# Attention mixer schedule: score look-ahead carried across head groups, and projection/down quarters placed by explicit needs

A Trainium2 kernel in raw Bass, reviewed for correctness before it was run.

## The reference

~~~python
import math
import jax, jax.numpy as jnp
from jax import lax
import numpy as np
D_MODEL = 1024
BATCH = 1
SEQ = 512
DEPTH = 2
HEAD_DIM = 64
SWA_Q_HEADS = 8
SWA_KV_HEADS = 2
SWA_GROUP = SWA_Q_HEADS // SWA_KV_HEADS
SWA_WINDOW = 128
MOBA_HEADS = 8
MOBA_BLOCK = 256
MOBA_TOPK = 3
MOBA_Q_CHUNK = 128
HGRN_HEADS = 8
HGRN_DK = D_MODEL // HGRN_HEADS
HGRN_DV = D_MODEL // HGRN_HEADS
HGRN_WIDTH = HGRN_HEADS * HGRN_DK
HGRN_CHUNK = 64
D_FF = 2816
N_EVEN = (DEPTH + 1) // 2
N_ODD = DEPTH // 2
DEEPNORM_ALPHA = (2 * DEPTH) ** 0.25
DEEPNORM_BETA = (8 * DEPTH) ** -0.25
FFN_RES_WEIGHT = 0.5
LN_EPS = 1e-5
RMS_EPS = 1e-6
ATTN_SCALE = HEAD_DIM ** -0.5
SWA_Q_W = SWA_Q_HEADS * HEAD_DIM
SWA_KV_W = SWA_KV_HEADS * HEAD_DIM
MOBA_W = MOBA_HEADS * HEAD_DIM
EVEN_SPLITS = (SWA_Q_W, SWA_Q_W + SWA_KV_W, SWA_Q_W + 2 * SWA_KV_W,
               SWA_Q_W + 2 * SWA_KV_W + MOBA_W, SWA_Q_W + 2 * SWA_KV_W + 2 * MOBA_W)
EVEN_IN_WIDTH = SWA_Q_W + 2 * SWA_KV_W + 3 * MOBA_W
EVEN_OUT_WIDTH = SWA_Q_W + MOBA_W
kernel_name = "hybrid_swa_moba_hgrn2_deepnorm_macaron"
def layer_norm(x, g, b):
    xf = x.astype(jnp.float32)
    mu = jnp.mean(xf, axis=-1, keepdims=True)
    var = jnp.mean(jnp.square(xf - mu), axis=-1, keepdims=True)
    return ((xf - mu) * lax.rsqrt(var + LN_EPS) * g.astype(jnp.float32) + b.astype(jnp.float32)).astype(x.dtype)
def rms_norm(x, g):
    xf = x.astype(jnp.float32)
    return xf * lax.rsqrt(jnp.mean(jnp.square(xf), axis=-1, keepdims=True) + RMS_EPS) * g.astype(jnp.float32)
def swiglu(x, w1, w3, w2):
    return (jax.nn.silu(x @ w1) * (x @ w3)) @ w2
def alibi_slopes(n):
    return 2.0 ** (-8.0 * jnp.arange(1, n + 1, dtype=jnp.float32) / n)
def swa_sink_attention(q, k, v, sinks, slopes):
    B, S = q.shape[0], q.shape[1]
    W = SWA_WINDOW
    nb = S // W
    f32 = jnp.float32
    qb = q.reshape(B, nb, W, SWA_KV_HEADS, SWA_GROUP, HEAD_DIM).astype(f32)
    kb = k.reshape(B, nb, W, SWA_KV_HEADS, HEAD_DIM).astype(f32)
    vb = v.reshape(B, nb, W, SWA_KV_HEADS, HEAD_DIM).astype(f32)
    pad = ((0, 0), (1, 0), (0, 0), (0, 0), (0, 0))
    kk = jnp.concatenate([jnp.pad(kb, pad)[:, :-1], kb], axis=2)
    vv = jnp.concatenate([jnp.pad(vb, pad)[:, :-1], vb], axis=2)
    scores = jnp.einsum('bnqhgd,bnkhd->bnhgqk', qb, kk) * ATTN_SCALE
    qi = jnp.arange(W)[:, None]
    kj = jnp.arange(2 * W)[None, :]
    dist = qi + W - kj
    band = (dist >= 0) & (dist < W)
    not_before_start = (jnp.arange(nb)[:, None, None] > 0) | (kj[None] >= W)
    valid = band[None] & not_before_start
    logits = scores - slopes.astype(f32)[:, :, None, None] * dist.astype(f32)
    logits = jnp.where(valid[None, :, None, None], logits, -jnp.inf)
    sink = sinks.astype(f32)[None, None, :, :, None, None]
    m = jnp.maximum(jnp.max(logits, axis=-1, keepdims=True), sink)
    p = jnp.exp(logits - m)
    denom = jnp.sum(p, axis=-1, keepdims=True) + jnp.exp(sink - m)
    o = jnp.einsum('bnhgqk,bnkhd->bnqhgd', p / denom, vv)
    return o.reshape(B, S, SWA_KV_HEADS * SWA_GROUP * HEAD_DIM)
def moba_attention(q, k, v, slopes):
    B, S, H, Dh = q.shape
    f32 = jnp.float32
    Sp = -(-S // MOBA_BLOCK) * MOBA_BLOCK
    pad = ((0, 0), (0, Sp - S), (0, 0), (0, 0))
    q = jnp.pad(q, pad)
    k = jnp.pad(k, pad)
    v = jnp.pad(v, pad)
    nb = Sp // MOBA_BLOCK
    nq = Sp // MOBA_Q_CHUNK
    Q = MOBA_Q_CHUNK
    K = min(MOBA_TOPK, nb)
    qh = jnp.transpose(q, (0, 2, 1, 3)).astype(f32)
    kb = jnp.transpose(k, (0, 2, 1, 3)).astype(f32).reshape(B, H, nb, MOBA_BLOCK, Dh)
    vb = jnp.transpose(v, (0, 2, 1, 3)).astype(f32).reshape(B, H, nb, MOBA_BLOCK, Dh)
    kmean = jnp.mean(kb, axis=3)
    q_chunks = qh.reshape(B, H, nq, Q, Dh).transpose(2, 0, 1, 3, 4)
    bidx = jnp.arange(B)[:, None, None, None]
    hidx = jnp.arange(H)[None, :, None, None]
    blk_pos = jnp.arange(MOBA_BLOCK)
    slope = slopes.astype(f32)[None, :, None, None]
    def one_chunk(args):
        c, qc = args
        t = c * Q + jnp.arange(Q)
        own = (c * Q) // MOBA_BLOCK
        gate = jnp.einsum('bhqd,bhnd->bhqn', qc, kmean)
        gate = jnp.where(jnp.arange(nb) < own, gate, -jnp.inf)
        top_val, top_idx = lax.top_k(gate, K)
        sel_ok = top_val > -jnp.inf
        kg = kb[bidx, hidx, top_idx]
        vg = vb[bidx, hidx, top_idx]
        s_sel = jnp.einsum('bhqd,bhqjkd->bhqjk', qc, kg) * ATTN_SCALE
        pos_sel = top_idx[..., None] * MOBA_BLOCK + blk_pos
        d_sel = (t[None, None, :, None, None] - pos_sel).astype(f32)
        s_sel = jnp.where(sel_ok[..., None], s_sel - slope[..., None] * d_sel, -jnp.inf)
        k_own = lax.dynamic_index_in_dim(kb, own, axis=2, keepdims=False)
        v_own = lax.dynamic_index_in_dim(vb, own, axis=2, keepdims=False)
        s_own = jnp.einsum('bhqd,bhkd->bhqk', qc, k_own) * ATTN_SCALE
        d_own = t[:, None] - (own * MOBA_BLOCK + blk_pos)[None, :]
        s_own = jnp.where(d_own >= 0, s_own - slope * d_own.astype(f32), -jnp.inf)
        n_sel = K * MOBA_BLOCK
        logits = jnp.concatenate([s_sel.reshape(B, H, Q, n_sel), s_own], axis=-1)
        p = jax.nn.softmax(logits, axis=-1)
        p_sel = p[..., :n_sel].reshape(B, H, Q, K, MOBA_BLOCK)
        p_own = p[..., n_sel:]
        return (jnp.einsum('bhqjk,bhqjkd->bhqd', p_sel, vg)
                + jnp.einsum('bhqk,bhkd->bhqd', p_own, v_own))
    out = lax.map(one_chunk, (jnp.arange(nq), q_chunks))
    out = out.transpose(1, 0, 3, 2, 4).reshape(B, Sp, H * Dh)
    return out[:, :S]
def hybrid_attention(x, w_in, sinks, w_out):
    B, S, _ = x.shape
    proj = x @ w_in
    qa, ka, va, qb, kb, vb = jnp.split(proj, EVEN_SPLITS, axis=-1)
    slopes = alibi_slopes(SWA_Q_HEADS + MOBA_HEADS)
    oa = swa_sink_attention(
        qa.reshape(B, S, SWA_KV_HEADS, SWA_GROUP, HEAD_DIM),
        ka.reshape(B, S, SWA_KV_HEADS, HEAD_DIM),
        va.reshape(B, S, SWA_KV_HEADS, HEAD_DIM),
        sinks.reshape(SWA_KV_HEADS, SWA_GROUP),
        slopes[:SWA_Q_HEADS].reshape(SWA_KV_HEADS, SWA_GROUP))
    ob = moba_attention(
        qb.reshape(B, S, MOBA_HEADS, HEAD_DIM),
        kb.reshape(B, S, MOBA_HEADS, HEAD_DIM),
        vb.reshape(B, S, MOBA_HEADS, HEAD_DIM),
        slopes[SWA_Q_HEADS:])
    o = jnp.concatenate([oa, ob], axis=-1).astype(x.dtype)
    return o @ w_out
def hgrn2(x, w_in, norm_g, w_out, lb):
    B, S, _ = x.shape
    f32 = jnp.float32
    proj = x @ w_in
    q, f, i, g = jnp.split(proj, 4, axis=-1)
    ff = f.astype(f32)
    lbf = lb.astype(f32)
    log_f = jnp.logaddexp(jnp.log(lbf), jnp.log1p(-lbf) + jax.nn.log_sigmoid(ff))
    k = (1.0 - lbf) * jax.nn.sigmoid(-ff)
    q = jax.nn.silu(q.astype(f32))
    v = i.astype(f32)
    nc = S // HGRN_CHUNK
    C = HGRN_CHUNK
    def to_chunks(a, dim):
        return a.reshape(B, nc, C, HGRN_HEADS, dim).transpose(1, 0, 3, 2, 4)
    qs, ks, gs = to_chunks(q, HGRN_DK), to_chunks(k, HGRN_DK), to_chunks(log_f, HGRN_DK)
    vs = to_chunks(v, HGRN_DV)
    causal = jnp.tril(jnp.ones((C, C), dtype=bool))
    def step(state, inp):
        qc, kc, vc, gc = inp
        b = jnp.cumsum(gc, axis=2)
        o_inter = jnp.einsum('bhtk,bhkv->bhtv', qc * jnp.exp(b), state)
        diff = b[:, :, :, None, :] - b[:, :, None, :, :]
        decay = jnp.exp(jnp.where(causal[:, :, None], diff, -jnp.inf))
        a = jnp.einsum('bhtk,bhsk,bhtsk->bhts', qc, kc, decay)
        o_intra = jnp.einsum('bhts,bhsv->bhtv', a, vc)
        b_last = b[:, :, -1:, :]
        new_state = (jnp.exp(b_last[:, :, 0, :])[..., None] * state
                     + jnp.einsum('bhsk,bhsv->bhkv', kc * jnp.exp(b_last - b), vc))
        return new_state, o_inter + o_intra
    state0 = jnp.zeros((B, HGRN_HEADS, HGRN_DK, HGRN_DV), f32)
    _, o = lax.scan(step, state0, (qs, ks, vs, gs))
    o = o.transpose(1, 0, 3, 2, 4).reshape(B, S, HGRN_HEADS, HGRN_DV)
    o = rms_norm(o, norm_g).reshape(B, S, HGRN_WIDTH) * jax.nn.silu(g.astype(f32))
    return o.astype(x.dtype) @ w_out
def setup_inputs(seed: int = 0) -> dict:
    key = jax.random.key(seed)
    ks = jax.random.split(key, 13)
    f32 = jnp.float32
    def nrm(k, shape, scale):
        return jax.random.normal(k, shape, f32) * scale
    return {
        "x": nrm(ks[0], (BATCH, SEQ, D_MODEL), 1.0),
        "ffn_w1": nrm(ks[1], (DEPTH, 2, D_MODEL, D_FF), D_MODEL ** -0.5),
        "ffn_w3": nrm(ks[2], (DEPTH, 2, D_MODEL, D_FF), D_MODEL ** -0.5),
        "ffn_w2": nrm(ks[3], (DEPTH, 2, D_FF, D_MODEL), D_FF ** -0.5 * DEEPNORM_BETA),
        "ln_g": 1.0 + nrm(ks[4], (DEPTH, 3, D_MODEL), 0.02),
        "ln_b": nrm(ks[5], (DEPTH, 3, D_MODEL), 0.02),
        "attn_w_in": nrm(ks[6], (N_EVEN, D_MODEL, EVEN_IN_WIDTH), D_MODEL ** -0.5),
        "attn_sinks": nrm(ks[7], (N_EVEN, SWA_Q_HEADS), 1.0),
        "attn_w_out": nrm(ks[8], (N_EVEN, EVEN_OUT_WIDTH, D_MODEL), EVEN_OUT_WIDTH ** -0.5 * DEEPNORM_BETA),
        "hgrn_w_in": nrm(ks[9], (N_ODD, D_MODEL, 4 * HGRN_WIDTH), D_MODEL ** -0.5),
        "hgrn_norm_g": 1.0 + nrm(ks[10], (N_ODD, HGRN_DV), 0.02),
        "hgrn_w_out": nrm(ks[11], (N_ODD, HGRN_WIDTH, D_MODEL), HGRN_WIDTH ** -0.5 * DEEPNORM_BETA),
        "hgrn_lower_bounds": nrm(ks[12], (DEPTH, HGRN_WIDTH), 0.1),
    }
def reference(x, ffn_w1, ffn_w3, ffn_w2, ln_g, ln_b, attn_w_in, attn_sinks, attn_w_out,
              hgrn_w_in, hgrn_norm_g, hgrn_w_out, hgrn_lower_bounds):
    lbs = jnp.cumsum(jax.nn.softmax(hgrn_lower_bounds.astype(jnp.float32), axis=0), axis=0)
    lbs = lbs - lbs[0:1]
    for l in range(DEPTH):
        j = l // 2
        h = swiglu(x, ffn_w1[l, 0], ffn_w3[l, 0], ffn_w2[l, 0])
        x = layer_norm(DEEPNORM_ALPHA * x + FFN_RES_WEIGHT * h, ln_g[l, 0], ln_b[l, 0])
        if l % 2 == 0:
            h = hybrid_attention(x, attn_w_in[j], attn_sinks[j], attn_w_out[j])
        else:
            h = hgrn2(x, hgrn_w_in[j], hgrn_norm_g[j], hgrn_w_out[j], lbs[l])
        x = layer_norm(DEEPNORM_ALPHA * x + h, ln_g[l, 1], ln_b[l, 1])
        h = swiglu(x, ffn_w1[l, 1], ffn_w3[l, 1], ffn_w2[l, 1])
        x = layer_norm(DEEPNORM_ALPHA * x + FFN_RES_WEIGHT * h, ln_g[l, 2], ln_b[l, 2])
    return x
_drawn_inputs = setup_inputs
def setup_inputs(seed=0):
    import zlib
    import numpy as np
    out = dict(_drawn_inputs(seed))
    spreads = {}
    factors = {'attn_sinks': 8.0, 'hgrn_norm_g': 23.349, 'hgrn_lower_bounds': 8.0}
    for name, (base, spread) in spreads.items():
        noise = np.random.default_rng([zlib.crc32(name.encode()), seed]).standard_normal(out[name].shape)
        drawn = base * np.exp(spread * noise) if base else spread * noise
        out[name] = __import__('jax').numpy.asarray(drawn.astype(out[name].dtype))
    for name, factor in factors.items():
        out[name] = (out[name] * factor).astype(out[name].dtype)
    return out
~~~

## The kernel before

This version passed the check below.

Parts that the change does not touch are left out, as marked.

~~~python
import numpy as np
import concourse.bass as bass
from concourse import mybir
from contextlib import ExitStack
F32 = mybir.dt.float32
F32R = mybir.dt.float32r
I32 = mybir.dt.int32
ALU = mybir.AluOpType
ACT = mybir.ActivationFunctionType
AX = mybir.AxisListType
P = 128
D = 1024
T = 512
DFF = 2816
NT = T // P
DC = D // P
GW = 256
NG = DFF // GW
SLAB = 2048
RING = 3
HALF = D // 2
ALPHA = 4.0 ** 0.25
LN_EPS = 1e-5 / (ALPHA * ALPHA)
RMS_EPS = 1e-6
LEVELS = [1, 2, 4, 8, 16, 32, 64]
MASK_STEPS = 1 + 2 * len(LEVELS)
TABLE_STEPS = 4 * 3 + 4 * 2
BLOCKS = 18
ARENA = 15360
FREE_AT_START = 4
HD = 64
SCALE = HD ** -0.5
SLOPES = [2.0 ** (-8.0 * (i + 1) / 16) for i in range(16)]
WINDOW = 128
FAR = 1.0e30
CH = 128
PHASES = [("ffn", (0, 0), (0, 0), 0.5), ("attn", 0, (0, 1), 1.0), ("ffn", (0, 1), (0, 2), 0.5),
          ("ffn", (1, 0), (1, 0), 0.5), ("hgrn", 0, (1, 1), 1.0), ("ffn", (1, 1), (1, 2), 0.5)]
SIZES = {"ffn": (3 * NG, NG), "attn": (13, 4), "hgrn": (20, 4)}
def layout(phases):
    out, s, k = [], 0, 0
    for ph in phases:
        out.append((s, k))
        s += SIZES[ph[0]][0]
        k += SIZES[ph[0]][1]
    return out, s
HGRN_PART = {"q": 0, "f": 1, "v": 2, "g": 3}
MIXER_SLABS = {
    "attn": ([("kv", 0), ("q", 0)],
             [[("q", 1), ("kb", 2)], [("q", 2), ("down", 0)],
              [("vb", 2), ("kb", 3), ("q", 3), ("down", 1)], [("vb", 3), ("down", 2)]]),
    "hgrn": ([("f", 0), ("q", 0)],
             [[("v", 0), ("g", 0), ("f", 1), ("q", 1), ("g", 1)], [("v", 1), ("down", 0), ("f", 2), ("q", 2), ("g", 2)],
              [("v", 2), ("f", 3), ("q", 3), ("down", 1)], [("v", 3), ("g", 3), ("down", 2)]]),
}
UNITS = [0, 4, 8, 16, 24]
def mixer_slabs(kind):
    first, between = MIXER_SLABS[kind]
    return first + [x for names in between for x in names] + [("down", 3)]
def blocks_until(kind, name, group):
    slabs = mixer_slabs(kind)
    return 2 * sum(x[0] != "down" for x in slabs[:slabs.index((name, group)) + 1])
def mixer_schedule(kind):
    steps, at = [], 2
    for g in range(4):
        fill = []
        for name, _ in MIXER_SLABS[kind][1][g]:
            fill += [("quarter", at, c) for c in range(4)]
            at += 1
        own = []
        if kind == "attn":
            a, b = UNITS[g], UNITS[g + 1]
            if g == 0:
                own += [("scores", 0), ("scores", 1)]
            if g >= 2:
                steps += fill[:4]
                fill = fill[4:]
            for u in range(a, b):
                own += [("turn_probs", u)] + ([("scores", u + 2)] if u + 2 < b else []) + [None, ("values", u), None]
            if g < 3:
                own += [("scores", b), ("scores", b + 1)]
            own.append(("turn_out", g))
            tail = []
        else:
            own = [x for a in range(0 if g == 0 else 2, 8) for x in (("level", g, a), None)]
            own += [("turn_keys", g), None, ("updates", g), None]
            tail, fill = fill[-4:], fill[:-4]
        gaps, put, seen = own.count(None), 0, 0
        for step in own:
            if step is not None:
                if step[0] == "updates":
                    steps += fill[put:4]
                    put = max(put, 4)
                steps.append(step)
                continue
            seen += 1
            upto = max(put, len(fill) * seen // gaps)
            steps += fill[put:upto]
            put = upto
        if kind == "hgrn":
            steps.append(("outputs", g))
            if g < 3:
                steps.append(("level", g + 1, 0))
            steps.append(("norm", g))
            steps += tail[:2]
            if g < 3:
                steps.append(("level", g + 1, 1))
            steps += tail[2:]
            steps.append(("turn_out", g))
    return steps
SWA_UNIT = ([(0, [0]), (1, [0, 1]), (2, [1, 2]), (3, [2, 3])], P)
MOBA_UNITS = [([(0, [0]), (2, [0, 1, 2]), (1, [0, 1])], 0), ([(3, [0, 1, 2, 3])], 0)]
def attention_unit(u):
    if u < 8:
        return u, SWA_UNIT[0], SWA_UNIT[1], True
    return 8 + (u - 8) // 2, *MOBA_UNITS[u % 2], u % 2 == 1
def decay_at(m):
    return 2 * T - 4 * T // m
def two_bank_units(u):
    return min(u, 8) + (max(u - 8, 0) + 1) // 2
def build_trunk(nc, x_in, w1, w3, w2, ln_g, ln_b, aw_in, sinks, aw_out, hw_in, hnorm, hw_out, lbs_in, out,
                phases=None):
    phases = PHASES if phases is None else phases
    bases, n_slabs = layout(phases)
    ffn_index = [sum(p[0] == "ffn" for p in phases[:n]) for n in range(len(phases))]
    last_phase = len(phases) - 1
    with ExitStack() as ctx:
        def sb(name, shape, dt=F32):
            return ctx.enter_context(nc.sbuf_tensor(name, shape, dt))
        def sem(name):
            return ctx.enter_context(nc.semaphore(name))
        raw = sb("raw", [P, RING, SLAB])
        w_hi = sb("w_hi", [P, RING, SLAB], F32R)
        w_lo = sb("w_lo", [P, RING, SLAB], F32R)
        x = sb("x", [P, NT, D])
        xt_hi = sb("xt_hi", [P, DC, T], F32R)
        xt_lo = sb("xt_lo", [P, DC, T], F32R)
        lng = sb("lng", [P, D])
        lnb = sb("lnb", [P, D])
        stats = sb("stats", [P, 2, 6])
        meanvar = sb("meanvar", [P, NT, 2])
        vareps = sb("vareps", [P, NT])
        rstd = sb("rstd", [P, NT])
        neghalf = sb("neghalf", [P, 8])
        ident = sb("ident", [P, P])
        gate = sb("gate", [P, 2, T])
        hid = sb("hid", [P, 2, T])
        h_hi = sb("h_hi", [P, 2, T], F32R)
        h_lo = sb("h_lo", [P, 2, T], F32R)
        psum = ctx.enter_context(nc.psum_tensor("psum", [P, 8 * T], F32))
        bank = [psum[:, i * T:(i + 1) * T] for i in range(8)]
        arena = sb("arena", [P, ARENA])
        cursor = [0]
        def cut(*shape):
            n = int(np.prod(shape))
            part = arena[:, cursor[0]:cursor[0] + n]
            cursor[0] += n
            assert cursor[0] <= ARENA
            if len(shape) == 2:
                return part.rearrange("p (a b) -> p a b", b=shape[1])
            if len(shape) == 3:
                return part.rearrange("p (a b c) -> p a b c", b=shape[1], c=shape[2])
            return part
        q_t = cut(2, 2, T)
        k_swa = cut(2, T)
        k_moba = cut(2, 2, T)
        v_swa = cut(NT, P)
        v_moba = cut(2, NT, GW)
        dist_swa = cut(7 * P)
        dist_moba = [cut(6 * P), cut(4 * P)]
        probs = cut(3, 7 * P)
        probs_t = cut(2, 7 * P)
        att_out = cut(NT, GW)
        cursor[0] = 0
        decay = cut(2, 2, T)
        qp = cut(2, 2, T)
        ks = cut(2, 2, T)
        values = cut(2, NT, GW)
        out_gate = cut(2, NT, GW)
        block_decay = cut(2 * T)
        squares = block_decay[:, 0:2 * T].rearrange("p (a b) -> p a b", b=P)
        within = cut(2, T)
        keys_tok = cut(2, T)
        normed = keys_tok.rearrange("p h n -> p (h n)").rearrange("p (t n) -> p t n", n=GW)
        state = cut(2, 3, P)
        sig_pos, sig_neg = gate, hid
        neg_max = sb("neg_max", [P, 3, 4])
        sums = sb("sums", [P, 4, 4])
        sink_part = sb("sink_part", [P, 4, 4])
        inv_sum = sb("inv_sum", [P, 4])
        total = sb("total", [P, 4])
        sink_b = sb("sink_b", [P, 8])
        neg_sink = sb("neg_sink", [P, 8])
        norm_b = sb("norm_b", [P, P])
        lb_rows = sb("lb_rows", [16, P])
        lb_t = sb("lb_t", [P, 2, 8])
        lb_m = sb("lb_m", [P, 8])
        lb_e = sb("lb_e", [P, 2, 8])
        lb_r = sb("lb_r", [P, 8])
        lower = sb("lower", [P, 8])
        span = sb("span", [P, 8])
        pair_mask_f = hid[:, 0, 0:7 * 64].rearrange("p (a b) -> p a b", b=64)
        pair_mask = sb("pair_mask", [P, 7, 64], mybir.dt.uint8)
        mean_sq = sb("mean_sq", [P, 8])
        rms_in = sb("rms_in", [P, 8])
        rms = sb("rms", [P, 8])
        x_loaded = sem("x_loaded")
        ident_zeroed = sem("ident_zeroed")
        consts_ready = sem("consts_ready")
        raw_landed = [sem(f"raw_landed{i}") for i in range(RING)]
        hi_ready = sem("hi_ready")
        lo_ready = sem("lo_ready")
        up1_done = sem("up1_done")
        up3_done = sem("up3_done")
        gate_done = sem("gate_done")
        hid_done = sem("hid_done")
        h_hi_done = sem("h_hi_done")
        h_lo_done = sem("h_lo_done")
        y_done = sem("y_done")
        y_added = sem("y_added")
        par_loaded = [sem(f"par_loaded{i}") for i in range(2)]
        stat_done = sem("stat_done")
        var_ready = sem("var_ready")
        rstd_ready = sem("rstd_ready")
        centred = sem("centred")
        ln_done = sem("ln_done")
        turn_done = sem("turn_done")
        xt_hi_done = sem("xt_hi_done")
        xt_lo_done = sem("xt_lo_done")
        out_stored = sem("out_stored")
        small_loaded = sem("small_loaded")
        lb_turned = sem("lb_turned")
        lb_exp = sem("lb_exp")
        set_up = sem("set_up")
        masks_step = sem("masks_step")
        proj_done = sem("proj_done")
        proj_kept = sem("proj_kept")
        kv_halves = sem("kv_halves")
        kv_copied = [sem(f"kv_copied{i}") for i in range(2)]
        scores_done = sem("scores_done")
        scores_kept = sem("scores_kept")
        max_ready = sem("max_ready")
        neg_max_ready = sem("neg_max_ready")
# ... lines 244 to 265 left out
        for n, ph in enumerate(phases):
            K0 = bases[n][1]
            if ph[0] == "ffn":
                G0 = NG * ffn_index[n]
                users += [(up1_done, 2 * G0 + 2, 2), (up3_done, 2 * G0 + 2, 2)]
                for g in range(1, NG):
                    users += [(up1_done, 2 * (G0 + g) + 2, 2), (y_done, 8 * (K0 + g), 8),
                              (up3_done, 2 * (G0 + g) + 2, 2)]
                users.append((y_done, 8 * (K0 + NG), 8))
            else:
                first_block = BLOCKS * sum(p[0] != "ffn" for p in phases[:n])
                blocks = 0
                for name, g in mixer_slabs(ph[0]):
                    if name == "down":
                        users.append((y_done, 8 * (K0 + g + 1), 8))
                    else:
                        blocks += 2
                        users.append((proj_done, first_block + blocks, 2))
        LAST_BANKS = bank[4:8] + bank[0:4]
        mixers_before = [sum(p[0] != "ffn" for p in phases[:n]) for n in range(len(phases))]
        block_base = [BLOCKS * m for m in mixers_before]
        out_base = [8 * m for m in mixers_before]
        def proj_bank(s, j):
            return 2 * s + j if s < 2 else j
        block = ctx.enter_context(nc.Block())
        def upto(at, i, by=1):
            return at if i is None else at + by * i
        @block.sync
        def _(sp):
# ... lines 295 to 305 left out
            def up_slab(w, g):
                return w[:, bass.ds(g * GW, GW)].rearrange("(c p) n -> p c n", p=P)
            def down_slab(w, g):
                return w[bass.ds(g * GW, GW), :].rearrange("(c p) n -> p c n", p=P)
            sp.dma_start(sink_b[:], sinks[0:1, :].broadcast_to([P, 8])).then_inc(small_loaded, 16)
            sp.dma_start(norm_b[:], hnorm[0:1, :].broadcast_to([P, P])).then_inc(small_loaded, 16)
# ... lines 312 to 315 left out
            for n, (kind, wi, ln, _w) in enumerate(phases):
# ... lines 317 to 334 left out
                else:
                    for s, (name, g) in enumerate(mixer_slabs(kind)):
                        if s == RING:
                            load_params(n)
                        if kind == "attn":
                            swa, moba = 8 * HD, 8 * HD + 4 * HD
                            col = {"q": g * GW if g < 2 else moba + (g - 2) * GW, "kv": swa,
                                   "kb": moba + 512 + (g - 2) * GW, "vb": moba + 1024 + (g - 2) * GW}
                            src = down_slab(aw_out[0], g) if name == "down" else \
                                aw_in[0][:, col[name]:col[name] + GW].rearrange("(c p) n -> p c n", p=P)
                        else:
                            src = down_slab(hw_out[0], g) if name == "down" else \
                                hw_in[0][:, HGRN_PART[name] * D + g * GW:HGRN_PART[name] * D + (g + 1) * GW]\
                                .rearrange("(c p) n -> p c n", p=P)
# ... lines 349 to 354 left out
        def _(pool):
            pool.memset(neghalf[:], -0.5).then_inc(consts_ready, 1)
            pool.memset(ident[:], 0.0).then_inc(ident_zeroed, 1)
            pool.wait_ge(ident_zeroed, 1)
            pool.affine_select(out=ident[:], in_=ident[:], compare_op=ALU.not_equal, fill=1.0, base=0,
                               pattern=[[-1, P]], channel_multiplier=1).then_inc(consts_ready, 1)
            steps = [0]
            def then(op):
                op.then_inc(masks_step, 1)
                steps[0] += 1
                pool.wait_ge(masks_step, steps[0])
            def distances(table, tile, keys, window):
                n = len(keys) * P
                then(pool.iota(table, pattern=[[-1, n]], base=(tile - keys[0]) * P, channel_multiplier=1,
                               allow_small_or_imprecise_dtypes=True))
                then(pool.affine_select(out=table, in_=table, compare_op=ALU.is_ge, fill=FAR,
                                        base=(tile - keys[0]) * P, pattern=[[-1, n]], channel_multiplier=1))
                if window:
                    then(pool.affine_select(out=table, in_=table, compare_op=ALU.is_ge, fill=FAR,
                                            base=WINDOW - 1 - (tile - keys[0]) * P, pattern=[[1, n]],
                                            channel_multiplier=-1))
            def attention_tables():
                for table, (tiles, _) in [(dist_swa, SWA_UNIT), (dist_moba[0], MOBA_UNITS[0]), (dist_moba[1], MOBA_UNITS[1])]:
                    at = 0
                    for tile, keys in tiles:
                        distances(table[:, at:at + len(keys) * P], tile, keys, table is dist_swa)
                        at += len(keys) * P
            then(pool.memset(pair_mask_f, 1.0))
            for a, m in enumerate(LEVELS):
                view = pair_mask_f[:, a, :].rearrange("p (b e) -> p b e", e=m)
                then(pool.affine_select(out=view, in_=view, compare_op=ALU.is_ge, fill=0.0, base=0,
                                        pattern=[[-2 * m, 64 // m], [0, m]], channel_multiplier=1))
                then(pool.affine_select(out=view, in_=view, compare_op=ALU.is_ge, fill=0.0, base=m - 1,
                                        pattern=[[2 * m, 64 // m], [0, m]], channel_multiplier=-1))
            def low(s, i=None):
# ... lines 390 to 399 left out
            for n, (kind, wi, ln, _w) in enumerate(phases):
# ... lines 401 to 411 left out
                else:
                    slabs, plan = mixer_slabs(kind), mixer_schedule(kind)
                    if kind == "attn":
                        attention_tables()
                    low(s0 + RING)
                    low(s0 + RING + 1)
                    held_back = []
                    for at, step in enumerate(plan):
                        if step[0] == "quarter" and step[2] == 3 and s0 + step[1] + RING < n_slabs:
                            if any(x[0] == "outputs" for x in plan[at + 1:at + 3]):
                                held_back.append(s0 + step[1] + RING)
                            else:
                                low(s0 + step[1] + RING)
                        if step[0] == "quarter" and step[2] == 3 and slabs[step[1]][0] == "g":
                            g = slabs[step[1]][1]
                            pool.wait_ge(small_loaded, 48)
# ... lines 428 to 441 left out
        def _(act):
# ... lines 443 to 479 left out
            def keep_block(kind, slabs, s, j, block):
# ... lines 481 to 489 left out
                elif name == "kv":
                    op = act.activation(v_swa, src.rearrange("p (t n) -> p t n", n=P), ACT.Copy)
                elif name == "kb":
                    op = act.activation(k_moba[:, g % 2, j, :], src, ACT.Copy)
                elif name == "vb":
                    op = act.activation(v_moba[:, g % 2, 2 * j:2 * j + 2, :], two_tiles, ACT.Copy)
                elif name == "f":
# ... lines 497 to 504 left out
                else:
                    op = act.activation(values[:, g % 2, 2 * j:2 * j + 2, :], two_tiles, ACT.Copy)
                op.then_inc(proj_kept, 1)
                if name == "kv" and j == 0:
# ... lines 509 to 512 left out
            def exponentials(u):
                head, tiles, _, _ = attention_unit(u)
                act.wait_ge(neg_max_ready, u + 1)
                at = 0
                for n_, (tile, keys) in enumerate(tiles):
                    part = probs[:, u % 3, at:at + len(keys) * P]
                    op = act.activation(part, part, ACT.Exp, bias=neg_max[:, u % 3, n_:n_ + 1],
                                        accum_out=sums[:, head % 4, tile:tile + 1])
                    at += len(keys) * P
                if head < 8:
                    op = act.activation(sink_part[:, head % 4, :], neg_max[:, u % 3, :], ACT.Exp,
# ... lines 524 to 534 left out
            for n, (kind, wi, ln, _w) in enumerate(phases):
# ... lines 536 to 555 left out
                else:
                    slabs, plan = mixer_slabs(kind), mixer_schedule(kind)
                    block, outs = block_base[n], out_base[n]
                    for s in range(2):
# ... lines 560 to 563 left out
                    for step in plan:
                        if step[0] == "quarter":
                            name = slabs[step[1]][0]
                            if name != "down" and step[2] % 2 == 1:
                                keep_block(kind, slabs, step[1], step[2] // 2, block)
                                block += 1
                            if step[2] == 3 and s0 + step[1] + RING < n_slabs:
                                high(s0 + step[1] + RING)
                        elif step[0] == "scores":
                            exponentials(step[1])
                        elif step[0] == "turn_probs":
                            probs_first_bank(step[1])
                        elif step[0] == "turn_keys":
# ... lines 577 to 579 left out
                        elif step[0] == "outputs":
                            for b in range(2):
                                act.wait_ge(outputs_done, 2 * step[1] + b + 1)
                                act.activation(squares[:, 4 * b:4 * b + 4, :],
                                               bank[4 + b].rearrange("p (a n) -> p a n", n=P),
                                               ACT.Square).then_inc(squares_done, 1)
                        elif step[0] == "turn_out":
                            turned_out_high(outs + 2 * step[1], K0 + step[1])
                if n < last_phase:
                    turn_all_high(n + 1, bases[n + 1][0] + 2)
        @block.vector
        def _(dve):
# ... lines 592 to 618 left out
            def logits(u):
                head, tiles, col, _ = attention_unit(u)
                width = sum(len(keys) for _, keys in tiles) * P
                table = dist_swa if u < 8 else dist_moba[u % 2]
# ... lines 623 to 629 left out
                dve.wait_ge(scores_kept, u + 1)
                at = 0
                for n_, (tile, keys) in enumerate(tiles):
                    op = dve.tensor_reduce(neg_max[:, u % 3, n_:n_ + 1], probs[:, u % 3, at:at + len(keys) * P],
                                           AX.X, ALU.max, negate=True)
                    at += len(keys) * P
                if head < 8:
                    op.then_inc(max_ready, 1)
# ... lines 638 to 641 left out
            def probs_second_bank(u):
                blocks = sum(len(keys) for _, keys in attention_unit(u)[1])
                if blocks > 4:
                    dve.wait_ge(probs_turned, u + 1)
                    dve.tensor_copy(probs_t[:, u % 2, 4 * P:blocks * P],
                                    bank[5][:, 0:(blocks - 4) * P]).then_inc(probs_t_dve, 1)
            def keep_head(u):
                head, _, _, ends = attention_unit(u)
                if not ends:
                    return
                dve.wait_ge(head_done, head + 1)
                dve.wait_ge(exp_done, u + 1)
# ... lines 654 to 668 left out
            def level(g, a):
                q_, k_, par = qp[:, g % 2], ks[:, g % 2], g % 2
                dve.wait_ge(level_done, 8 * g + a + 1)
                if a == 0:
# ... lines 673 to 677 left out
                    dve.wait_ge(level_kept, 8 * g + 1)
                    return
                m = LEVELS[a - 1]
                n_ = T // (2 * m)
                pairs = "p h (b two e) -> p (h b) two e"
                at = within[:].rearrange(pairs, two=2, e=m)[:, :, 1, :]
                dst = at.rearrange("p (x b) e -> p x b e", b=64 // m)
                dve.copy_predicated(dst, pair_mask[:, a - 1, :].rearrange("p (b e) -> p b e", e=m)[:, None, :, :]
                                    .broadcast_to([P, 8, 64 // m, m]),
# ... lines 687 to 764 left out
            dve.wait_ge(lb_exp, 1)
            dve.tensor_tensor(lb_m[:], lb_t[:, 0, :], lb_t[:, 1, :], ALU.max).then_inc(set_up, 1)
            dve.wait_ge(set_up, 1)
            dve.tensor_tensor(lb_t[:], lb_t[:], lb_m[:, None, :].broadcast_to([P, 2, 8]),
# ... lines 769 to 783 left out
            for n, (kind, wi, ln, weight) in enumerate(phases):
# ... lines 785 to 795 left out
                else:
                    slabs, plan = mixer_slabs(kind), mixer_schedule(kind)
                    banks = bank[0:2] if kind == "attn" else bank[6:8]
                    outs = out_base[n]
# ... lines 800 to 804 left out
                    for step in plan:
                        if step[0] == "quarter":
                            name, g = slabs[step[1]]
                            if name == "down":
                                add_piece(K0 + g, 2 * step[2], weight, banks)
                                add_piece(K0 + g, 2 * step[2] + 1, weight, banks)
                            if name == "f" and step[2] % 2 == 1:
                                decays_and_keys(g, step[2] // 2, block_base[n])
                        elif step[0] == "scores":
                            logits(step[1])
                        elif step[0] == "turn_probs":
                            probs_second_bank(step[1])
                        elif step[0] == "values":
                            keep_head(step[1])
                        elif step[0] == "level":
                            level(step[1], step[2])
                        elif step[0] == "updates":
                            states(step[1])
                        elif step[0] == "outputs":
                            mean_squares(step[1])
                        elif step[0] == "norm":
                            norm_outputs(step[1])
                        elif step[0] == "turn_out":
                            for j in range(2):
                                dve.wait_ge(h_hi_done, 2 * (K0 + step[1]) + j + 1)
# ... lines 830 to 833 left out
        def _(pe):
            def three(out_, w, xs, first, last):
                pe.matmul(out_, w[0], xs[0], start=first, stop=False)
                pe.matmul(out_, w[0], xs[1], start=False, stop=False)
                return pe.matmul(out_, w[1], xs[0], start=False, stop=last)
            def features(out_, slot, j, tok):
                for c in range(DC):
                    cols = slice(c * GW + j * P, c * GW + (j + 1) * P)
                    mm = three(out_, (w_hi[:, slot, cols], w_lo[:, slot, cols]),
                               (xt_hi[:, c, tok], xt_lo[:, c, tok]), c == 0, c == DC - 1)
                return mm
            def turn(turn_no, t):
                if t >= 2:
# ... lines 847 to 861 left out
            def begin(n, first_two):
                K = bases[n][1]
# ... lines 864 to 878 left out
                first_two(1, 1)
            def down(s, K, banks, i=None):
                for t in range(NT):
                    down_quarter(s, K, t, banks, i)
# ... lines 883 to 897 left out
            def token_tiles(out_, slot, tiles, n_, first_col):
                for t in tiles:
                    at = t * n_ % T
                    tok = slice(t * P, (t + 1) * P)
                    for c in range(DC):
                        cols = slice(c * GW + first_col, c * GW + first_col + n_)
                        mm = three(out_[:, at:at + n_], (xt_hi[:, c, tok], xt_lo[:, c, tok]),
                                   (w_hi[:, slot, cols], w_lo[:, slot, cols]), c == 0, c == DC - 1)
                return mm
            def mixer_first_two(s0, slabs):
                def first_two(s, half):
                    for j in range(2):
# ... lines 910 to 915 left out
                        if half:
                            mm.then_inc(proj_done, 1)
                return first_two
            def ffn_first_two(s0):
                def first_two(s, half):
                    tok = slice(half * T // 2, (half + 1) * T // 2)
                    for j in range(2):
                        mm = features(bank[2 * s + j][:, tok], (s0 + s) % RING, j, tok)
                        if half:
                            mm.then_inc((up1_done, up3_done)[s], 1)
                return first_two
            def projected(s, name, quarter, block):
                slot = s % RING
                j, half = divmod(quarter, 2)
                if quarter == 0:
                    pe.wait_ge(lo_ready, s + 1)
                if half == 0:
                    pe.wait_ge(proj_kept, block - 1)
                out_ = bank[j]
                token_major = name in ("v", "g", "vb")
                if not token_major:
                    for c in range(4 * half, 4 * half + 4):
# ... lines 938 to 942 left out
                if half == 1:
                    mm.then_inc(proj_done, 1)
            def scores(u, blocks_needed):
                head, tiles, col, _ = attention_unit(u)
                g = head // 4
                rows = slice((head % 2) * HD, (head % 2 + 1) * HD)
# ... lines 949 to 951 left out
                if u == 0:
                    pe.wait_ge(kv_copied[0], 16)
                    pe.wait_ge(kv_copied[1], 16)
                at = 2 * T + col
                for tile, keys in tiles:
                    kt = k_swa[rows, g, :] if head < 8 else k_moba[rows, g % 2, (head % 4) // 2, :]
                    mm = pe.matmul(psum[:, at:at + len(keys) * P],
                                   q_t[rows, g % 2, (head % 4) // 2, tile * P:(tile + 1) * P],
                                   kt[:, keys[0] * P:(keys[-1] + 1) * P], start=True, stop=True)
                    at += len(keys) * P
                mm.then_inc(scores_done, 1)
            def turn_probs(u, K):
                blocks = sum(len(keys) for _, keys in attention_unit(u)[1])
                pe.wait_ge(exp_done, u + 1)
                if u:
# ... lines 967 to 973 left out
            def weigh_values(u, blocks_needed):
                head, tiles, _, ends = attention_unit(u)
                pe.wait_ge(proj_kept, blocks_needed)
                pe.wait_ge(probs_t_act, u + 1)
# ... lines 978 to 1010 left out
            def turn_keys(g, K0):
                pe.wait_ge(level_kept, 8 * g + 8)
                pe.wait_ge(h_lo_done, 2 * (K0 + g)) if K0 + g else None
                for h in range(2):
                    for c in range(4):
                        mm = pe.transpose(bank[4 + h][:, c * P:(c + 1) * P], ks[:, g % 2, h, c * P:(c + 1) * P], ident[:])
                    mm.then_inc(keys_turned, 1)
            def updates(g, blocks_needed):
                pe.wait_ge(keys_tok_ready, 2 * g + 2)
                pe.wait_ge(proj_kept, blocks_needed)
                for h in range(2):
                    for c in range(3):
                        mm = pe.matmul(bank[2 + h][:, c * P:(c + 1) * P], keys_tok[:, h, c * P:(c + 1) * P],
                                       values[:, g % 2, c, h * P:(h + 1) * P], start=True, stop=True)
                mm.then_inc(updates_done, 1)
            def outputs(g):
                pe.wait_ge(states_ready, g + 1)
                for c in range(4):
                    for h in range(2):
                        out_ = bank[4 + c // 2][:, (c % 2) * GW + h * P:(c % 2) * GW + (h + 1) * P]
                        chunk = slice(c * P, (c + 1) * P)
                        mm = pe.matmul(out_, within[:, h, chunk], values[:, g % 2, c, h * P:(h + 1) * P],
                                       start=True, stop=c == 0)
                        if c:
                            mm = pe.matmul(out_, qp[:, g % 2, h, chunk], state[:, h, c - 1, :], start=False, stop=True)
                    if c % 2:
                        mm.then_inc(outputs_done, 1)
            def turn_out(src):
                for j in range(2):
                    for t in range(NT):
# ... lines 1041 to 1045 left out
            for n, (kind, wi, ln, _w) in enumerate(phases):
                s0, K0 = bases[n]
                if kind == "ffn":
                    G0 = NG * ffn_index[n]
                    begin(n, ffn_first_two(s0))
                    with pe.Fori(0, NG - 1) as i:
                        up(s0 + 2, G0 + 1, up1_done, gate_done, 0, i)
                        down(s0 + 3, K0, bank[4:8], i)
                        up(s0 + 4, G0 + 1, up3_done, hid_done, 2, i)
                    down(s0 + 3 * NG - 1, K0 + NG - 1, LAST_BANKS)
                else:
                    slabs, plan = mixer_slabs(kind), mixer_schedule(kind)
                    banks = bank[0:2] if kind == "attn" else bank[6:8]
                    first = block_base[n]
                    block = first + 4
                    begin(n, mixer_first_two(s0, slabs))
                    for step in plan:
                        what, g = step[0], step[1]
                        if what == "quarter":
                            name, group = slabs[step[1]]
                            if name == "down":
                                if step[2] == 0 and kind == "attn":
                                    pe.wait_ge(proj_kept, block)
                                down_quarter(s0 + step[1], K0 + group, step[2], banks)
                            else:
                                if kind == "attn" and step[2] == 0:
                                    downs = sum(x[0] == "down" for x in slabs[:step[1]])
                                    pe.wait_ge(y_added, 8 * (K0 + downs) + FREE_AT_START)
                                projected(s0 + step[1], name, step[2], block)
                                block += step[2] % 2
                        elif what == "scores":
                            group = attention_unit(step[1])[0] // 4
                            scores(step[1], first + blocks_until(kind, "q", group))
                        elif what == "turn_probs":
                            turn_probs(step[1], K0 + attention_unit(step[1])[0] // 4)
                        elif what == "values":
                            group = attention_unit(step[1])[0] // 4
                            weigh_values(step[1], first + (blocks_until(kind, "vb", group) if group > 1 else 2))
                        elif what == "level":
                            level_products(g, step[2], first + blocks_until(kind, "q", g))
                        elif what == "turn_keys":
                            turn_keys(g, K0)
                        elif what == "updates":
                            updates(g, first + blocks_until(kind, "v", g))
                        elif what == "outputs":
                            outputs(g)
                        elif what == "norm":
                            pass
                        elif kind == "attn":
                            pe.wait_ge(head_kept, 4 * g + 4)
                            pe.wait_ge(probs_t_act, UNITS[g + 1])
                            pe.wait_ge(probs_t_dve, two_bank_units(UNITS[g + 1]))
                            turn_out(att_out)
                        else:
                            pe.wait_ge(normed_ready, g + 1)
                            turn_out(normed)
                    for t in range(NT):
                        down_quarter(s0 + len(slabs) - 1, K0 + 3, t, LAST_BANKS)
_INS = ["x", "ffn_w1", "ffn_w3", "ffn_w2", "ln_g", "ln_b", "attn_w_in", "attn_sinks", "attn_w_out",
        "hgrn_w_in", "hgrn_norm_g", "hgrn_w_out", "hgrn_lower_bounds"]
def kernel(**inputs):
# ... lines 1107 to 1110 left out
    for name in _INS:
        a = np.ascontiguousarray(inputs[name])
        arrays[f"in_{name}"] = a
        args.append(nc.dram_tensor(f"in_{name}", a.shape, mybir.dt.from_np(a.dtype), kind="ExternalInput").ap())
    args.append(nc.dram_tensor("out_x", (1, T, D), F32, kind="ExternalOutput").ap())
    build_trunk(nc, *args)
    return run_bass_kernel_spmd(nc, [arrays], core_ids=[0]).results[0]["out_x"]
~~~

## The change

The attention plan used to restart its two-unit score look-ahead at every head group and to flush a whole value slab before groups 2 and 3. The new plan issues `("scores", u + 2)` behind every `turn_probs(u)`, across group borders, and moves the `vb` slab of group 2 into group 1's filler. It also leaves some filler after `turn_out`, so that the tensor engine has work while the turned output is split. A new helper `needs` names the slab that a step depends on, and the scheduler puts that slab's remaining quarters in front of the step.

~~~diff
--- before.py
+++ after.py
@@ -46,10 +46,10 @@
     return out, s
 HGRN_PART = {"q": 0, "f": 1, "v": 2, "g": 3}
 MIXER_SLABS = {
     "attn": ([("kv", 0), ("q", 0)],
-             [[("q", 1), ("kb", 2)], [("q", 2), ("down", 0)],
-              [("vb", 2), ("kb", 3), ("q", 3), ("down", 1)], [("vb", 3), ("down", 2)]]),
+             [[("q", 1), ("kb", 2)], [("q", 2), ("down", 0), ("vb", 2)],
+              [("kb", 3), ("q", 3), ("down", 1)], [("vb", 3), ("down", 2)]]),
     "hgrn": ([("f", 0), ("q", 0)],
              [[("v", 0), ("g", 0), ("f", 1), ("q", 1), ("g", 1)], [("v", 1), ("down", 0), ("f", 2), ("q", 2), ("g", 2)],
               [("v", 2), ("f", 3), ("q", 3), ("down", 1)], [("v", 3), ("g", 3), ("down", 2)]]),
 }
@@ -59,39 +59,48 @@
     return first + [x for names in between for x in names] + [("down", 3)]
 def blocks_until(kind, name, group):
     slabs = mixer_slabs(kind)
     return 2 * sum(x[0] != "down" for x in slabs[:slabs.index((name, group)) + 1])
+def needs(kind, step):
+    what, at = step[0], step[1]
+    if what == "updates":
+        return "v", at
+    if what == "turn_out":
+        return "down", at - 1
+    if what == "scores":
+        return "q", attention_unit(at)[0] // 4
+    if what == "values":
+        return "vb", attention_unit(at)[0] // 4
+    return None
 def mixer_schedule(kind):
-    steps, at = [], 2
+    steps, at, names = [], 2, mixer_slabs(kind)
     for g in range(4):
         fill = []
-        for name, _ in MIXER_SLABS[kind][1][g]:
+        for _ in MIXER_SLABS[kind][1][g]:
             fill += [("quarter", at, c) for c in range(4)]
             at += 1
         own = []
         if kind == "attn":
             a, b = UNITS[g], UNITS[g + 1]
             if g == 0:
                 own += [("scores", 0), ("scores", 1)]
-            if g >= 2:
-                steps += fill[:4]
-                fill = fill[4:]
             for u in range(a, b):
-                own += [("turn_probs", u)] + ([("scores", u + 2)] if u + 2 < b else []) + [None, ("values", u), None]
+                own += [("turn_probs", u)] + ([("scores", u + 2)] if u + 2 < UNITS[4] else []) + [None, ("values", u), None]
+            own.append(("turn_out", g))
             if g < 3:
-                own += [("scores", b), ("scores", b + 1)]
-            own.append(("turn_out", g))
+                own.append(None)
             tail = []
         else:
             own = [x for a in range(0 if g == 0 else 2, 8) for x in (("level", g, a), None)]
             own += [("turn_keys", g), None, ("updates", g), None]
             tail, fill = fill[-4:], fill[:-4]
         gaps, put, seen = own.count(None), 0, 0
         for step in own:
             if step is not None:
-                if step[0] == "updates":
-                    steps += fill[put:4]
-                    put = max(put, 4)
+                last = ("quarter", names.index(needs(kind, step)), 3) if needs(kind, step) in names else None
+                if last in fill:
+                    steps += fill[put:fill.index(last) + 1]
+                    put = max(put, fill.index(last) + 1)
                 steps.append(step)
                 continue
             seen += 1
             upto = max(put, len(fill) * seen // gaps)
~~~

## The check

The check is the build for the chip, then a run in the instruction-level simulator with its race detector on. The run must end, and the outputs must be finite and agree with the reference within bounds. The ways it can end:

A. it passes
B. a data race: two accesses to the same memory (SBUF, PSUM or DRAM) that nothing orders, a PSUM bank conflict among them
C. a semaphore race: a wait that different increments can meet, or an increment or clear that is not ordered with a wait and can change what the wait sees
D. deadlock or hang: instructions wait on each other for ever, whether the build finds the cycle, the simulator stops, or the run times out
E. NaN or inf turns up in an output or on the way
F. wrong values: finite, but they differ from the reference by more than the check allows
G. a read of memory that was never written or still holds another tile's data, or an access out of bounds
H. the build refuses the kernel: no space, an operand or instruction that the hardware rules do not allow, or a check of the builder such as low-precision accumulation
I. the chip stops the program with an error

## The review, before the run

**Slab order.** Flattened, `MIXER_SLABS["attn"]` is the same before and after: kv, q0, q1, kb2, q2, down0, vb2, kb3, q3, down1, vb3, down2, down3. Ring slots, DMA order, `users`, `blocks_until` (q1 6, q2 10, vb2 12, q3 16, vb3 18) and `downs` are therefore unchanged. Only the interleaving with attention units moves.

**New plan.**
- g=0: 8 quarters, 9 gaps. `scores 4` arrives with `put`=3 and flushes q1.3. `scores 5` finds `put`=5, takes the empty slice `fill[5:4]`, and `max` keeps 5. kb2.3 follows `turn_out 0`.
- g=1: 12 quarters, 9 gaps. q2 is complete before `values 5`, so `scores 8` flushes nothing. down0 is complete before `turn_probs 7`. vb2.2 and vb2.3 follow `turn_out 1`, before `values 8`.
- g=2: 12 quarters, 17 gaps. q3 is complete (`put`=8) when `scores 16` comes. `turn_out 2` flushes down1.3.
- g=3: `values 16` flushes all of vb3. down2 is finished by gap 16, before `turn_out 3`.

Every quarter appears once and in order. A `None` from `needs` is neither in `names` nor in `fill`. For hgrn, v is the first slab of each group, so the flush ends at 4 as before.

**q_t, two halves.** q2 overwrites the half of units 0–3, and q3 that of units 4–7. Scores 3 and 7 precede those projections in PE order, and ACT copies only after the projection. On the read side, `scores` receives `first + blocks_until(kind, "q", group)`. k_moba and v_moba have one half per MoBA group and no reuse.

**sums and sink_part, indexed `head % 4`.** This deserves the least trust, because exponentials now run ahead over the group border. `exponentials(4)` writes entry 0 after `values 1` in the plan. `keep_head` for head 0 ran earlier on DVE, and ACT waits `neg_max_ready, u + 1`, raised by `logits(4)` later on DVE. Unit 5 comes after `keep_head` of head 1, unit 8 after head 4, and unit 16 after head 8 (kept at unit 9). The reads come first in every case.

**probs and neg_max, `u % 3`.** Scores u+2 reuse the entry of u-1. `turn_probs(u-1)` is earlier on PE and itself waited `exp_done`. This is the old in-group distance.

**probs_t, `u % 2`.** The order of turn_probs and values is unchanged.

**PSUM banks.** The Trainium skill's PSUM page makes overlapping accesses by two engines to one bank and quadrant an error.
- Banks 0/1: a down waits `proj_kept, block`. vb2 waits `y_added` for one down, vb3 for two.
- Banks 2/3: scores are the only user between the first projections and the last down, with the same spacing as inside a group.
- Banks 4/5: `turn_out` waits `head_kept`, `probs_t_act` and `probs_t_dve`. It still precedes the next group's first `turn_probs`, which receives the K of the new group.
- Banks 6/7: the values order is unchanged.

**h_hi/h_lo and att_out.** down(g-1) finishes in the plan before `turn_out(g)`, enforced by `("down", at - 1)`. At g=0 that is ("down", -1), which is absent and harmless. `turn_out(g)` still precedes the next group's `keep_head`.

**Deadlock.** PE, ACT, DVE and Pool walk the same list. The new waits seen on PE point to earlier steps. `exponentials(u)` needs `logits(u)` of the same step, which needs PE's scores; that chain has no cycle. vb3.0 after `turn_probs 16` waits for down1's additions, which DVE reaches before `turn_out 2`. Ring refills stay tied to quarter 3.

**Numerics, shapes, build.** The same instructions run on the same operands, with no new memory or dtype. `attention_unit` is defined later in the module but called only during the build.

The residual risk is in left-out waits, such as those in `logits` or `keep_block`, if one encodes the old interleaving. The visible ones count by unit or block.

Chances: A 92, B 3, C 1, D 2, E 0.3, F 1, G 0.4, H 0.2, I 0.1.
Forecast: A.

## The result

The version passed the check.

## An earlier try

An earlier version of this change deadlocked:

~~~text
DeadlockException: Deadlock detected!
simulate(): machine quiescent with 62 timeline(s) still parked — deadlock:
  core 0 I-121: parked on SemWait { wait: SyncWait { sync_type: semaphore, id: 107, ant_name: Some("lo_ready"), wait_mode: sem_ge_imm, wait_value: Some(39), wait_reg: None }, receive_overhead_ns: 0 }
  core 0 I-1818: parked on SemWait { wait: SyncWait { sync_type: semaphore, id: 137, ant_name: Some("scores_done"), wait_mode: sem_ge_imm, wait_value: Some(5), wait_reg: None }, receive_overhead_ns: 11 }
  core 0 I-3998: parked on DeviceAcquire { device: Engine { engine: PE, component: WAIT_STAGE }, role: OTHER, parts: DeviceParts { mask: 65535, mode: 0 } }
  core 0 I-3998: parked on SemWait { wait: SyncWait { sync_type: semaphore, id: 133, ant_name: Some("proj_kept"), wait_mode: sem_ge_imm, wait_value: Some(6), wait_reg: None }, receive_overhead_ns: 29 }
  core 0 I-3999: parked on DeviceAcquire { device: Engine { engine: PE, component: WAIT_STAGE }, role: OTHER, parts: DeviceParts { mask: 65535, mode: 0 } }
  core 0 I-4000: parked on DeviceAcquire { device: Engine { engine: PE, component: WAIT_STAGE }, role: OTHER, parts: DeviceParts { mask: 65535, mode: 0 } }
[cut]
~~~

From that version to this one:

~~~diff
--- before.py
+++ after.py
@@ -54,49 +54,58 @@
               [("v", 2), ("f", 3), ("q", 3), ("down", 1)], [("v", 3), ("g", 3), ("down", 2)]]),
 }
 UNITS = [0, 4, 8, 16, 24]
 def mixer_slabs(kind):
     first, between = MIXER_SLABS[kind]
     return first + [x for names in between for x in names] + [("down", 3)]
 def blocks_until(kind, name, group):
     slabs = mixer_slabs(kind)
     return 2 * sum(x[0] != "down" for x in slabs[:slabs.index((name, group)) + 1])
+def needs(kind, step):
+    what, at = step[0], step[1]
+    if what == "updates":
+        return "v", at
+    if what == "turn_out":
+        return "down", at - 1
+    if what == "scores":
+        return "q", attention_unit(at)[0] // 4
+    if what == "values":
+        return "vb", attention_unit(at)[0] // 4
+    return None
 def mixer_schedule(kind):
-    steps, at = [], 2
+    steps, at, names = [], 2, mixer_slabs(kind)
     for g in range(4):
         fill = []
-        for name, _ in MIXER_SLABS[kind][1][g]:
+        for _ in MIXER_SLABS[kind][1][g]:
             fill += [("quarter", at, c) for c in range(4)]
             at += 1
         own = []
         if kind == "attn":
             a, b = UNITS[g], UNITS[g + 1]
             if g == 0:
                 own += [("scores", 0), ("scores", 1)]
-            if g == 3:
-                steps += fill[:4]
-                fill = fill[4:]
             for u in range(a, b):
                 own += [("turn_probs", u)] + ([("scores", u + 2)] if u + 2 < UNITS[4] else []) + [None, ("values", u), None]
             own.append(("turn_out", g))
             if g < 3:
                 own.append(None)
             tail = []
         else:
             own = [x for a in range(0 if g == 0 else 2, 8) for x in (("level", g, a), None)]
             own += [("turn_keys", g), None, ("updates", g), None]
             tail, fill = fill[-4:], fill[:-4]
         gaps, put, seen = own.count(None), 0, 0
         for step in own:
             if step is not None:
-                if step[0] == "updates":
-                    steps += fill[put:4]
-                    put = max(put, 4)
+                last = ("quarter", names.index(needs(kind, step)), 3) if needs(kind, step) in names else None
+                if last in fill:
+                    steps += fill[put:fill.index(last) + 1]
+                    put = max(put, fill.index(last) + 1)
                 steps.append(step)
                 continue
             seen += 1
             upto = max(put, len(fill) * seen // gaps)
             steps += fill[put:upto]
             put = upto
         if kind == "hgrn":
             steps.append(("outputs", g))
             if g < 3:
~~~

## Which parts matter

Each of these was run through the same check:

- the change without its part at lines 50 to 51 (from `[[("q", 1), ("kb", 2)], [("q", 2), ("down", 0)],`) of the kernel before: passed the check
- the change without its part at lines 75 to 82 (from `if g >= 2:`) of the kernel before: passed the check

## Why

**The scores that now cross a group border.** This is the riskiest part, because `("scores", u + 2)` is now emitted while the next group's query slab may be only partly projected. In group 0 the filler is q1.0–q1.3 and kb2.0–kb2.3, with 9 gaps. `scores 4` follows `turn_probs 2`, after four gaps, so `put` is 8 * 4 // 9 = 3 and q1.3 has not been placed.

On PE, `scores(step[1], first + blocks_until(kind, "q", group))` asks for 2 × 3 = 6 blocks kept: two each of kv, q0 and q1. The sixth comes only after q1.3.

In this version `needs` returns `("q", 1)` for that step. `steps += fill[put:fill.index(last) + 1]` then puts q1.3 in front of `scores 4`.

**The earlier try decides this.** It had the same slab lists, look-ahead and gaps, but flushed only for `updates` and, at the start of group 3, that group's first four quarters. In its PE order q1.2 comes first, then `scores 4`, then q1.3 in the next gap. The waiter is `scores 4`. The holder is q1.3, later in the same in-order stream, so PE waits for work behind itself.

The report agrees: PE is parked on `proj_kept` at 6, and another instruction waits for `scores_done` at 5, which is unit 4. The wait for `lo_ready` at 39 fits as a consequence. The attention slabs start at 33, and Pool's `low` at the q1.3 step is for slab 33 + 2 + 3 = 38. Which engine I-121 belongs to is not shown.

**The other borders by count.**
- `scores 8` comes after four of group 1's gaps: 12 * 4 // 9 = 5, so q2 is complete.
- `scores 16` comes after twelve of group 2's 17 gaps: 12 * 12 // 17 = 8, so kb3 and q3 are complete.
- `values 16` comes with `put` at 0, and the flush places all of vb3.
- `turn_out 2` comes with `put` at 11, and `return "down", at - 1` brings down1.3 in front of it.

Only the `scores 4` flush is shown by a run to be needed. Removing the `turn_out` rule alone was not run.

**The two parts left out.** With vb2 back in group 2 the kernel passed. `needs` then names `("vb", 2)` for `values 8` and places that slab before it, and the flattened slab order is the same either way. With the old look-ahead and flush restored the kernel also passed. There `scores 4` and `scores 5` stand behind all of group 0's gaps, so q1 is already complete. So the slab move is not needed for correctness. The flush for `scores` is made necessary by the longer look-ahead together with the ninth gap behind `turn_out`: with eight gaps, 8 * 4 // 8 = 4 would place q1.3 before `scores 4` (by count, not run).

**Buffers reused across heads.** `sums` and `sink_part` are indexed `head % 4`. `exponentials(4)` writes entry 0, which `keep_head` read for head 0 at `values 0`. ACT first passes `act.wait_ge(neg_max_ready, u + 1)`, which depends on `logits(4)`, and DVE reaches that after `keep_head`. Head 12 starts at unit 16, behind `values 9`, where head 8 ends. `probs` and `neg_max` use `u % 3`, and the distance of two units is what the old plan had inside a group.

**Small slips that would break it (not run).** Dropping the `+ 1` after `fill.index(last)` in both lines leaves q1.3 behind `scores 4` again; dropping it in the slice alone would lose q1.3 from the plan. Setting `put` to the flush end without `max` would move it from 5 back to 4 at `scores 5`, and a later gap would place kb2.0 a second time.

**Not settled.** Several waits stand in lines left out, including parts of `scores`, `logits`, `keep_head` and `turn_out`. The passing run covers them, but the text does not show which of them carries each order.

## On a chip

The check's race detector counts PSUM bank conflicts and reported none, but no run on a chip is shown to confirm that the engines never meet in one PSUM bank and quadrant. The Trainium skill's PSUM page says the hardware does not arbitrate such a meeting but raises an error and can return wrong data. Whether the new interleaving is faster on a chip rests on nothing shown.

## The review in hindsight

The forecast was right. The deciding step is the count "`scores 4` arrives with `put`=3 and flushes q1.3". It is the place where the earlier try stopped, and the review found it from the gap arithmetic alone. The counts for groups 1 to 3 hold as well.

One real flaw is the ranking. The review gave least trust to `sums` and `sink_part`, which are ordered through `neg_max_ready`. It left the q1.3 flush as one item in a list of counts. On this point its deadlock paragraph says that "The new waits seen on PE point to earlier steps". It does not say that for `scores 4` this is true only because of the flush, or that without it PE waits for `proj_kept` at 6 on its own later quarter.

## What to carry to other kernels

When a schedule lets a consumer run further ahead, count at every border whether the producer's last piece stands before the consumer in the same engine's order. Spreading filler evenly over gaps does not ensure it: here 8 * 4 // 9 gave 3 pieces where 4 were needed, and the earlier try deadlocked. Placing the named producer's remaining pieces in front of the consumer let the plan pass the check, also with the slab lists in their older grouping.
